# A change to a kernel

A Trainium2 kernel in raw Bass. Each change is traced through the code before it is run; then its result is given, and at the end why.

## The inputs

From the reference program:

~~~python
D_MODEL = 2048
BATCH = 1
SEQ = 512
DEPTH = 1
DEC_BATCH = 8
DEC_SEQ = 1
PAST_LEN = 2048
PAGE_SIZE = 128
HEAD_DIM = 64
D_RWKV = D_MODEL // 2
D_ATT = D_MODEL - D_RWKV
D_MIX = D_RWKV + D_ATT
N_RWKV_HEADS = D_RWKV // HEAD_DIM
N_ATT_HEADS = D_ATT // HEAD_DIM
LORA_W = 96
LORA_A = 96
SHIFT_W = 3 * D_RWKV + LORA_W + LORA_A
D_IN = SHIFT_W + D_RWKV + 4 * D_ATT
DIL_PATTERNS = ((128, 1), (512, 4), (2048, 16))
WIN_MAX = max(w for w, _ in DIL_PATTERNS)
BLK = 128
RMS_EPS = 1e-6
GN_EPS = 64e-5
L2_EPS = 1e-12
kernel_name = 'rwkv7_dilated_swa_parallel_heads_step'
_drawn_inputs = setup_inputs
def setup_inputs(seed: int = 0) -> dict:
    key = jax.random.key(seed)
    ks = jax.random.split(key, 24)
    f32 = jnp.float32
    buf = min(WIN_MAX, PAST_LEN)
    nrm = lambda k, shape, s: s * jax.random.normal(k, shape, f32)
    return {
        'x_prompt': nrm(ks[0], (BATCH, SEQ, D_MODEL), 1.0),
        'x_sample': nrm(ks[1], (DEC_BATCH, DEC_SEQ, D_MODEL), 1.0),
        'state_wkv': nrm(ks[2], (DEC_BATCH, N_RWKV_HEADS, HEAD_DIM, HEAD_DIM), 0.3),
        'state_shift': nrm(ks[3], (DEC_BATCH, SHIFT_W), 1.0),
        'cache_k_win': nrm(ks[4], (DEC_BATCH, buf, N_ATT_HEADS, HEAD_DIM), 1.0),
        'cache_v_win': nrm(ks[5], (DEC_BATCH, buf, N_ATT_HEADS, HEAD_DIM), 1.0),
        'norm_w': 1.0 + nrm(ks[6], (D_MODEL,), 0.05),
        'w_in': nrm(ks[7], (D_MODEL, D_IN), D_MODEL ** -0.5),
        'mu_shift': jax.random.uniform(ks[8], (SHIFT_W,), f32, 0.0, 1.0),
        'w0': jax.random.uniform(ks[9], (D_RWKV,), f32, -2.5, 0.5),
        'w_up': nrm(ks[10], (LORA_W, D_RWKV), 0.5 * LORA_W ** -0.5),
        'a0': nrm(ks[11], (D_RWKV,), 0.5),
        'a_up': nrm(ks[12], (LORA_A, D_RWKV), 0.5 * LORA_A ** -0.5),
        'k_k': 0.85 + nrm(ks[13], (D_RWKV,), 0.05),
        'k_a': 1.0 + nrm(ks[14], (D_RWKV,), 0.05),
        'r_k': nrm(ks[15], (N_RWKV_HEADS, HEAD_DIM), 0.1),
        'gn_w': 1.0 + nrm(ks[16], (D_RWKV,), 0.05),
        'gn_b': nrm(ks[17], (D_RWKV,), 0.05),
        'q_norm': 1.0 + nrm(ks[18], (HEAD_DIM,), 0.05),
        'k_norm': 1.0 + nrm(ks[19], (HEAD_DIM,), 0.05),
        'w_out': nrm(ks[20], (D_MIX, D_MODEL), D_MIX ** -0.5),
    }
def setup_inputs(seed=0):
    import zlib
    import numpy as np
    out = dict(_drawn_inputs(seed))
    spreads = {}
    factors = {'k_k': 3.301, 'gn_w': 2.974, 'gn_b': 3.022, 'q_norm': 8.0}
    for name, (base, spread) in spreads.items():
        noise = np.random.default_rng([zlib.crc32(name.encode()), seed]).standard_normal(out[name].shape)
        drawn = base * np.exp(spread * noise) if base else spread * noise
        out[name] = __import__('jax').numpy.asarray(drawn.astype(out[name].dtype))
    for name, factor in factors.items():
        out[name] = (out[name] * factor).astype(out[name].dtype)
    return out
~~~

## The kernel

This version passes the check below. Parts that the changes do not touch are left out, as marked.

~~~python
from contextlib import ExitStack
import numpy as np
import concourse.bass as bass
from concourse import mybir
from concourse.alu_op_type import AluOpType as ALU
ACT = mybir.ActivationFunctionType
F32 = mybir.dt.float32
F32R = mybir.dt.float32r
D = 2048
T = 512
NB = 8
TT = T + NB
HT = TT // 2
HD = 64
DR = D // 2
NH = DR // HD
PAIRS = NH // 2
KT = D // 128
LORA = 96
SHIFT = 3 * DR + 2 * LORA
DIN = SHIFT + DR + 4 * DR
OFF_A = (0, DR, 2 * DR, SHIFT)
OFF_B = tuple(SHIFT + DR * (1 + j) for j in range(4))
# ... lines 24 to 39 left out
ROW_MU = ROW_NW + KT
# ... lines 41 to 71 left out
    mult = multiplicity(dist)
# ... lines 73 to 82 left out
    at, n = {}, 0
    for k, v in table.items():
        at[k] = (n, n + v.shape[1])
# ... lines 86 to 89 left out
class Steps:
    def __init__(self, names, ahead=True):
# ... lines 92 to 94 left out
        self.index = {k: j for j, k in enumerate(names)}
        assert len(self.index) == self.n
        self.turn = 0
    def at(self, i, name):
        return i * self.n + (self.first + self.index[name] + 1)
    def start(self, i):
        return i * self.n + self.first
    def one(self, name):
        assert self.names[self.turn % self.n] == name, (self.names[self.turn % self.n], name)
        self.turn += 1
        return 1
# ... lines 106 to 120 left out
UNITS = 4 * KT
# ... lines 122 to 126 left out
JS = [(h, b) for b in range(QB) for h in range(2)]
# ... lines 128 to 131 left out
OWN = 3 * KT
# ... lines 133 to 142 left out
    out, at = {}, 0
# ... lines 144 to 147 left out
def build(nc, x_prompt, x_sample, state_wkv, state_shift, cache_k, cache_v, norm_w, w_in, mu_shift,
# ... lines 149 to 164 left out
    with ExitStack() as ctx:
        def sb(name, shape, dt=F32):
            return ctx.enter_context(nc.sbuf_tensor(name, shape, dt))
        def sem(name):
            return ctx.enter_context(nc.semaphore(name))
        XH = sb("XH", [128, KT, TT], F32R)
        XL = sb("XL", [128, KT, TT], F32R)
# ... lines 172 to 184 left out
        def bc(a, n):
            return a.unsqueeze(1).to_broadcast([a.shape[0], n, a.shape[1]])
        s_const, s_rows, s_srow = sem("const_landed"), sem("param_rows_landed"), sem("shift_rows_landed")
        s_ident, s_nrow = sem("ident_landed"), sem("norm_rows_landed")
        s_xt = [sem(f"x_landed{t}") for t in range(5)]
        s_w = [sem(f"w_landed{j}") for j in range(4)]
        s_lu = sem("lora_up_landed")
        s_hi, s_lo = sem("half_rounded"), sem("half_rest")
        s_half, s_evac = sem("half_multiplied"), sem("tile_evacuated")
        s_zero = sem("pair_buffers_zeroed")
        p_pe, p_act, p_dve, p_pool = sem("pro_pe"), sem("pro_act"), sem("pro_dve"), sem("pro_pool")
        a_pe, a_act, a_dve, a_pool = sem("a_pe"), sem("a_act"), sem("a_dve"), sem("a_pool")
        b_pe, b_act, b_dve, b_pool = sem("b_pe"), sem("b_act"), sem("b_dve"), sem("b_pool")
        c_pe, c_act, c_dve, c_pool, c_hi = sem("c_pe"), sem("c_act"), sem("c_dve"), sem("c_pool"), sem("c_pool_hi")
        s_passed = sem("waits_passed")
        a_mix, b_sq = sem("a_token_shift"), sem("b_squares")
        o_ltail, o_tail, o_state, o_mix = sem("lora_tail_out"), sem("tail_out"), sem("state_out"), sem("mix_out")
        o_k, o_v, o_skv = sem("k_out"), sem("v_out"), sem("sample_kv_out")
        s_krow, s_vrow = sem("k_row_landed"), sem("v_row_landed")
        s_kc, s_vc = sem("k_cache_landed"), sem("v_cache_landed")
# ... lines 205 to 211 stand in the diff
        XTOK = pro.take(5, D)
        ROWT = pro.take(128)
        SROW = pro.take(SHIFT)
        SSQ = pro.take(16)
        SQJ = pro.take(D)
        ROWN, NWC = pro.take(128), pro.take(KT)
        aa = Arena(AREN, ARENA_N)
        TW, AD = aa.take(TT), aa.take(TT)
        LU = aa.take(2, 128)
        S0 = aa.take(8, HD)
        z_at, z_end = aa.pos, aa.pos + 4 * (TT + 1)
        Z = aa.take(4, TT + 1)
        PAR, PGN, SSP = aa.take(NPV - 2), aa.take(2), aa.take(3, NB)
        m3_at = aa.pos
        M3 = aa.take(3, TT)
        A_, GG, BON = aa.take(TT), aa.take(TT), aa.take(TT)
        DCS = aa.take(NB)
        GL, G = aa.take(NC), aa.take(NC)
        mixo_end = aa.pos + TT
        BT, KTL = aa.take(TT), aa.take(T)
# ... lines 232 to 267 left out
        ZB = Z[:, :, 1:TT + 1]
# ... lines 269 to 276 left out
        KN, GGB = ba.take(TT), ba.take(TT)
# ... lines 278 to 298 left out
        DVE_P = Steps(["zrow", "bias", "pn", "xn4", "xn0", "f4", "xn1", *xg("f", 0), "xn2", *xg("f", 1), "xn3", *xg("f", 2),
# ... lines 300 to 309 left out
        ACT_A = Steps(["ksq", "sgw", "sga", "sgg", "tail", "e1", "e2", "ln", "rn", "g", "dcs", "vec",
# ... lines 311 to 325 left out
        POOL_A = Steps(["gate", "zf"])
        nj = len(JS)
        two_on = lambda s, j: [f"{s}{j + 2}"] if j + 2 < nj else []
# ... lines 329 to 331 left out
        ACT_B = Steps(["ln", "rn", "tokk", "tokv", "stok", "sgg", "ex0", "ex1",
                       *[x for j in range(nj) for x in [f"tp{j}"] + two_on("ex", j)], "sex", "pwc", "avc"])
        DVE_B = Steps(["kn", "qn", "sl",
                       *[x for t in range(3) for x in (f"pr{t}", f"rd{t}")],
                       "mx0", "mx1", *[x for j in range(nj) for x in [f"pm{j}", f"rz{j}", f"pn{j}"] + two_on("mx", j)],
                       "gate", "smx", "spm", "srz", "spn", "mixp", "mixs"])
# ... lines 338 to 344 left out
        def group_b(i):
            return i * 2 + (1 + 2 * PAIRS)
        GROUP_C = 1 + 4 * PAIRS
# ... lines 348 to 351 left out
        turned_s = XTOK[:, 4, 0:KT * NB].rearrange("p (k c) -> p k c", k=KT)
        def load_half(sp, g, k, src):
            if not (isinstance(g, int) and 4 * g + k < 4):
                sp.wait_ge(s_hi, g * 4 + (k - 3))
                sp.wait_ge(s_lo, g * 4 + (k - 3))
            sp.dma_start(WR[:, k % 4, :, 0:src.shape[2]], src).then_inc(s_w[k % 4], 16)
        def round_half(act, g, k, M=128):
            act.wait_ge(s_w[k % 4], (g + (k // 4 + 1)) * 16)
            place = (4 * g + k) % 3
            if 4 * g + k >= 3:
                act.wait_ge(s_half, g * 4 + (k - 2))
            act.activation(WH[:, place, :, 0:M], WR[:, k % 4, :, 0:M], ACT.Copy).then_inc(s_hi, 1)
        def rest_half(pool, g, k, M=128):
# ... lines 365 to 367 left out
            if 4 * g + k >= 3:
                pool.wait_ge(s_half, g * 4 + (k - 2))
# ... lines 370 to 373 left out
        def multiply_unit(pe, g, u, M=128, at=None):
            t, kt, k = u // KT, u % KT, u // 8 if at is None else at
# ... lines 376 to 381 left out
            for n, (w, x) in enumerate(((WH, XH), (WH, XL), (WL, XH))):
                for hf in range(2):
                    mm = pe.matmul(acc[0:M, hf, 0:HT], w[:, (4 * g + k) % 3, j, 0:M], x[:, kt, hf * HT:(hf + 1) * HT],
                                   start=(kt == 0 and n == 0), stop=(kt == KT - 1 and n == 2))
            if u % 8 == 7:
                mm.then_inc(s_half, 1)
        def evacuate(act, g, t, dst, M=128, at=None):
            act.wait_ge(s_half, g * 4 + (2 * t + 2 if at is None else at + 1))
# ... lines 390 to 395 left out
        def act_feed(act, span, g, name, dst, ahead=True):
            for u in span[name]:
                if u % 8 == 1:
                    round_half(act, g, u // 8 + 2)
                if u % KT == KT - 1:
                    evacuate(act, g, u // KT, dst(u // KT))
# ... lines 402 to 422 left out
        P_ = {k: PAR[:, j:j + 1] for j, k in enumerate(PV[:NPV - 2])}
        eps_rms, eps_gn, ln_back = BIAS[:, 0:1], BIAS[:, 1:2], BIAS[:, 2:3]
        def w_half(off, i, k):
            cols = w_view[:, :, off:off + DR].rearrange("p t (i c) -> p t i c", i=PAIRS)
            return cols[:, 8 * (k % 2):8 * (k % 2) + 8, i, :]
        @block.sync
        def _(sp):
# ... lines 430 to 432 left out
            sp.dma_start(ROWN[0:KT, :], norm_w.rearrange("(i c) -> i c", c=128)).then_inc(s_nrow, 16)
# ... lines 434 to 437 left out
            for k in range(4):
                load_half(sp, 0, k, lora_half(k))
# ... lines 440 to 448 left out
            for j, v in enumerate((q_norm, k_norm)):
# ... lines 450 to 454 left out
            for s, n in ((o_tail, 32), (o_state, 32), (o_mix, 16), (o_sst, 16), (o_k, 16), (o_v, 16), (o_skv, 32),
                         (s_krow, 16), (s_vrow, 16), (c_dve, 2), (c_pe, 2), (o_y[0], 32), (o_y[1], 32)):
                sp.sem_inc(s, n)
            for k in range(8):
                load_half(sp, group_a(0), k, w_half(OFF_A[k // 2], 0, k))
# ... lines 460 to 476 left out
            for i in range(1, PAIRS):
                for k in range(8):
                    load_half(sp, group_a(i), k, w_half(OFF_A[k // 2], i, k))
                    if k == 2 and i > 1:
                        states(i - 1)
                        states_out(i - 2)
                    if k == 3:
                        lora_up(i)
            def cache_room():
                sp.wait_ge(a_pe, PE_A.at(PAIRS - 1, "st"))
                sp.wait_ge(a_dve, DVE_A.at(PAIRS - 1, "s3"))
                sp.wait_ge(o_vec, 32 * PAIRS)
                sp.wait_ge(o_sst, done(0, PAIRS, 16))
                sp.wait_ge(o_state, done(0, PAIRS, 32))
                sp.wait_ge(o_tail, done(0, PAIRS, 32))
            def caches(i, parts=(0, 1)):
                for n in parts:
                    dst, view, s = ((KC, kc_view, s_kc), (VC, vc_view, s_vc))[n]
                    if i > 0:
                        if n == 0:
                            sp.wait_ge(b_dve, DVE_B.at(i - 1, "pr2"))
                        else:
                            sp.wait_ge(b_pe, PE_B.at(i - 1, "av"))
                    cols = view.rearrange("s b (i c) -> s b i c", i=PAIRS)
                    sp.dma_start(dst[:, 0, :, :], cols[WIN - 128:WIN, :, i, :]).then_inc(s, 16)
# ... lines 502 to 515 stand in the diff
            sp.dma_start(CB, const_b).then_inc(s_cb, 16)
            caches(0)
# ... lines 518 to 524 stand in the diff
            caches(PAIRS - 1, (0,))
            for k in range(2):
                load_half(sp, GROUP_C, k, wo_half(0, (0, 2)[k]))
            caches(PAIRS - 1, (1,))
            for k in range(2, 4):
                load_half(sp, GROUP_C, k, wo_half(0, (1, 3)[k - 2]))
            def x_again(m, t):
                cols = xp.rearrange("p t (m u c) -> p t m u c", u=2, c=128)
                scol = xs.rearrange("b (m u c) -> b m u c", u=2, c=128)
# ... lines 534 to 543 stand in the diff
                sp.dma_start(XL[:, a:b, :].bitcast(F32), mt[:, a:b, :]).then_inc(s_mt[q], 16)
            sp.wait_ge(b_pe, PE_B.start(PAIRS))
            sp.wait_ge(b_act, ACT_B.start(PAIRS))
            sp.wait_ge(b_dve, DVE_B.start(PAIRS))
            for t in range(2):
                x_again(0, t)
            for m in range(1, D // 256):
                for k in range(3 if m == 1 else 0, 4):
                    load_half(sp, m + GROUP_C, k, wo_half(m, k))
                for t in range(2):
                    x_again(m, t)
        @block.gpsimd
        def _(pool):
            pool.sem_inc(a_pool, POOL_A.n)
            pool.sem_inc(b_pool, POOL_B.n)
            def rest_x(name, full, low, high):
                pool.wait_ge(p_act, ACT_P.at(0, f"hi{name}"))
                pool.tensor_tensor(low, full, high.bitcast(F32), ALU.subtract)\
                    .then_inc(p_pool, POOL_P.one(f"lo{name}"))
            rest_x("4", turned_s, XL[:, :, T:TT], XH[:, :, T:TT])
            for t in range(2):
# ... lines 565 to 570 left out
            def pair_a(i, g, ahead=True):
# ... lines 572 to 574 left out
                pool.wait_ge(a_act, ACT_A.at(i, "sgg"))
                pool.tensor_tensor(GG, GG, Z[:, 3, 1:TT + 1], ALU.mult).then_inc(a_pool, POOL_A.one("gate"))
# ... lines 577 to 580 left out
                for name in PE_A.names[PE_A.index["tokb"]:]:
                    feed(name)
            for i in range(0, PAIRS - 1):
                pair_a(i, group_a(i + 1))
            pair_a(PAIRS - 1, group_b(0))
            def pair_b(i, g, span):
                def feed(name):
                    pool_feed(pool, span, g, name)
                feed("ssum")
                pool.wait_ge(b_dve, DVE_B.at(i, "sl"))
                pool.sem_inc(s_passed, 1)
                pool.wait_ge(s_cb, 16)
                for h in range(2):
                    bt = pool.tensor_scalar(BTB[:, h, :], cb["dist"], SL[:, h:h + 1], 1.0, ALU.mult, ALU.mult)
                bt.then_inc(b_pool, POOL_B.one("bt"))
                pool.tensor_scalar(BTS[0:16, :], cb["sdist"][0:16, :], SSL[0:16, :], 1.0, ALU.mult, ALU.mult)\
                    .then_inc(b_pool, POOL_B.one("bts"))
                for name in PE_B.names[1:]:
                    feed(name)
            for i in range(0, PAIRS - 1):
                pair_b(i, group_b(i + 1), span_b if i < PAIRS - 2 else span_short)
# ... lines 602 to 608 stand in the diff
                    pool.wait_ge(c_act, 1)
                pool.tensor_tensor(XL[:, k, :], XL[:, k, :].bitcast(F32), XH[:, k, :].bitcast(F32),
                                   ALU.subtract).then_inc(c_pool, 1)
                if k in (9, 13):
                    rest_half(pool, GROUP_C, 2 + (k == 13))
                if k == 14:
                    rest_half(pool, GROUP_C, 4)
            for m in range(1, D // 256):
                for k in range(1 if m == 1 else 0, 4):
                    rest_half(pool, m + GROUP_C, k)
        @block.tensor
        def _(pe):
            pe.sem_inc(a_pe, PE_A.n)
            pe.sem_inc(b_pe, PE_B.n)
            pe.wait_ge(s_ident, 16)
            pe.wait_ge(s_nrow, 16)
            pe.transpose(HB[:, 3, 0:KT], ROWN[0:KT, :], ident[0:KT, 0:KT]).then_inc(p_pe, PE_P.one("nrow"))
            pe.wait_ge(p_dve, DVE_P.at(0, "xn4"))
            for k in range(KT):
                tr = pe.transpose(HB[:, 0, NB * k:NB * (k + 1)], XTOK[0:NB, 4, 128 * k:128 * (k + 1)], ident[0:NB, 0:NB])
            tr.then_inc(p_pe, PE_P.one("x4"))
            done_with = ["f4", *[f"f{t}{q}" for t, q in groups]]
            for n, (t, q) in enumerate(groups, 1):
# ... lines 632 to 638 left out
            for k in range(KT):
# ... lines 640 to 652 left out
            for u in range(KT, 2 * KT):
                multiply_unit(pe, 0, u, LORA)
            for u in range(UNITS):
                if u == 2 * KT:
# ... lines 657 to 665 left out
            def pair_a(i, g):
# ... lines 667 to 673 left out
                for j, act_in in enumerate((TW, AD)):
# ... lines 675 to 696 left out
                for v, src in enumerate((M3[:, 0], None, KP, M3[:, 2], KK, KKA)):
# ... lines 698 to 701 left out
                def grams(c, banks):
                    for src, vec in enumerate((BT, KTL)):
# ... lines 704 to 737 left out
                for l in range(1, last):
                    for h, bank in (("a", 0), ("b", 2)):
# ... lines 740 to 744 left out
                        pe.sem_inc(s_passed, 1)
# ... lines 746 to 750 left out
                    for h, bank_y, bank_x in (("a", 1, 0), ("b", 3, 2)):
# ... lines 752 to 754 left out
                        pe.sem_inc(s_passed, 1)
# ... lines 756 to 767 left out
                for h, bank in (("a", 0), ("b", 1)):
                    pe.wait_ge(a_dve, DVE_A.at(i, f"x{last - 1}{h}"))
                    pe.sem_inc(s_passed, 1)
# ... lines 771 to 775 left out
                for h, bank in (("a", 2), ("b", 3)):
# ... lines 777 to 780 left out
                    pe.sem_inc(s_passed, 1)
# ... lines 782 to 846 left out
            pair_a(PAIRS - 1, group_b(0))
            def mix_unit(n):
                t, kt = n // 8 % 2, n // 16 * 8 + n % 8
                pe.wait_ge(c_pool, kt + 1)
                multiply_unit(pe, GROUP_C, t * KT + kt, at=n // 8)
            def pair_b(i, g, span, last_one=False):
                def fill(name):
                    pe_fill(pe, span, g, name)
                    if last_one and name in BEHIND_LAST:
# ... lines 856 to 858 left out
                pe.wait_ge(b_dve, DVE_B.start(i))
# ... lines 860 to 865 left out
                pe.wait_ge(b_act, ACT_B.at(i, "ln"))
                pe.wait_ge(b_dve, DVE_B.at(i, "kn"))
# ... lines 868 to 870 left out
                for t in range(QB):
                    mm = pe.transpose(HB[:, 1, 128 * t:128 * (t + 1)], ZB[:, 2, 128 * t:128 * (t + 1)], ident)
# ... lines 873 to 875 left out
                pe.transpose(HB[0:NB, 2, 128:256], ZB[:, 2, T:TT], ident).then_inc(b_pe, PE_B.one("stok"))
                fill("stok")
                pe.wait_ge(b_dve, DVE_B.at(i, "qn"))
                pe.wait_ge(b_act, ACT_B.at(i, "tokv"))
# ... lines 880 to 884 left out
                def score(b):
                    n = 128 * (b + 1)
                    pe.wait_ge(b_dve, DVE_B.at(i, f"mx{2 * b - 1}" if b else "pr2"))
# ... lines 888 to 893 left out
                for b in range(QB):
                    if b + 1 < QB:
                        score(b + 1)
                    for h in range(2):
                        j = 2 * b + h
                        pe.wait_ge(b_dve, DVE_B.at(i, f"pn{j}"))
                        pe.wait_ge(b_act, ACT_B.at(i, f"tp{j - 1}" if j else "stok"))
# ... lines 901 to 904 left out
                    pe.wait_ge(b_act, ACT_B.at(i, f"tp{2 * b + 1}"))
# ... lines 906 to 913 left out
                pe.wait_ge(b_dve, DVE_B.at(i, f"pn{nj - 1}"))
                at = 0
                for t, n in enumerate(TS):
# ... lines 917 to 920 left out
                pe.wait_ge(b_dve, DVE_B.at(i, "spn"))
                pe.sem_inc(s_passed, 1)
                at = 0
                for t, n in enumerate(TS):
# ... lines 925 to 928 left out
                pe.wait_ge(b_act, ACT_B.at(i, "pwc"))
                pe.wait_ge(s_vc, (i + 1) * 48)
                pe.wait_ge(s_vrow, done(1, i, 16))
                for t, n in enumerate(TS):
# ... lines 933 to 937 left out
                pe.wait_ge(b_act, ACT_B.at(i, "avc"))
                pe.sem_inc(s_passed, 1)
# ... lines 940 to 945 left out
            for i in range(0, PAIRS - 1):
                pair_b(i, group_b(i + 1), span_b if i < PAIRS - 2 else span_short)
            pair_b(PAIRS - 1, group_b(PAIRS - 1), span_own, last_one=True)
            def by_token(m, t):
                pe.wait_ge(s_evac, m * 2 + (2 * GROUP_C + t + 1))
# ... lines 951 to 954 left out
            def out_pair(m, first=False):
                if first:
                    for n in (*range(LAST_UNITS, 23), *range(24, 31), 23, 31):
                        mix_unit(n)
                    pe.wait_ge(b_dve, DVE_B.start(PAIRS))
                    by_token(m, 0)
                else:
                    for u in range(2 * KT):
                        multiply_unit(pe, m + GROUP_C, u)
                        if u == 5:
                            by_token(m - 1, 1)
                        if u == KT + 5:
# ... lines 967 to 972 left out
        def _(act):
            act.sem_inc(a_act, ACT_A.n)
            act.sem_inc(b_act, ACT_B.n)
            act.wait_ge(p_dve, DVE_P.at(0, "bias"))
            act.preload_act_table_set("natural_log_exp_and_others")
# ... lines 978 to 1005 left out
            round_half(act, 0, 0, LORA)
            round_half(act, 0, 1, LORA)
            round_x(3)
            round_half(act, 0, 2, LORA)
            round_half(act, 0, 3, LORA)
            act.wait_ge(p_dve, DVE_P.at(0, "lz"))
            evacuate(act, 0, 0, two(ZL[0:LORA, 0, 1:TT + 1]), LORA)
            round_half(act, group_a(0), 0)
            round_half(act, group_a(0), 1)
            evacuate(act, 0, 1, two(ZL[0:LORA, 1, 1:TT + 1]), LORA)
            for k in range(1, 8):
                round_half(act, group_a(0), k + 1)
# ... lines 1018 to 1034 left out
            round_half(act, group_a(0), 9)
            act.wait_ge(o_ltail, 32)
            def pair_a(i, g, z_next, then_b=False):
                def feed(name):
                    act_feed(act, span_a, g, name, z_next)
                if i == 0:
                    act.preload_act_table(ACT.Sigmoid)
# ... lines 1042 to 1045 left out
                act.activation(two(SGW), HB[:, 0:2, 0:HT], ACT.Sigmoid, bias=P_["w0"]).then_inc(a_act, ACT_A.one("sgw"))
                act.activation(two(A_), HB[:, 2:4, 0:HT], ACT.Sigmoid, bias=P_["a0"]).then_inc(a_act, ACT_A.one("sga"))
                act.wait_ge(s_evac, group_a(i) * 2 + 4)
                act.wait_ge(a_dve, DVE_A.start(i))
                act.activation(GG, Z[:, 3, 1:TT + 1], ACT.Sigmoid).then_inc(a_act, ACT_A.one("sgg"))
# ... lines 1051 to 1053 left out
                act.preload_act_table_set("natural_log_exp_and_others")
# ... lines 1055 to 1138 left out
                if not then_b:
                    act.preload_act_table(ACT.Sigmoid)
# ... lines 1141 to 1144 left out
            def next_a(i):
                def dst(s):
                    if s == 0:
                        act.wait_ge(a_pool, POOL_A.at(i, "gate"))
# ... lines 1149 to 1151 left out
            def squares(i):
                act.wait_ge(s_evac, group_b(i) * 2 + 2)
# ... lines 1154 to 1156 left out
                    act.wait_ge(a_dve, DVE_A.at(PAIRS - 1, "bon"))
                    act.wait_ge(a_pe, PE_A.at(PAIRS - 1, "vec"))
                for j in range(2):
                    sq = act.activation(SQ[:, j, :], ZB[:, j, :], ACT.Square)
                sq.then_inc(b_sq, 1)
            pair_a(0, group_a(1), next_a(0))
            for i in range(1, PAIRS - 1):
                pair_a(i, group_a(i + 1), next_a(i))
            pair_a(PAIRS - 1, group_b(0), next_a(PAIRS - 1), then_b=True)
            mix_out(PAIRS - 1)
            def pair_b(i, g, span, fills=True):
                def dst(s):
                    if s == 0:
                        act.wait_ge(b_dve, DVE_B.at(i, "qn"))
                        act.wait_ge(b_pe, PE_B.at(i, "stok"))
                    if s == 3 and fills:
                        act.wait_ge(b_dve, DVE_B.at(i, "gate"))
                    return two(ZB[:, s, :])
                def feed(name):
                    act_feed(act, span, g, name, dst, ahead=True)
# ... lines 1177 to 1184 stand in the diff
                    ln = act.activation(two(LN[:, j, :]), HB[:, 2 * j:2 * j + 2, 0:HT], ACT.Ln, bias=eps_rms)
                ln.then_inc(b_act, ACT_B.one("ln"))
                act.wait_ge(b_act, ACT_B.at(i, "ln"))
                for j in range(2):
                    rn = act.activation(RNB[:, j, :], LN[:, j, :], ACT.Exp, scale=-0.5)
                rn.then_inc(b_act, ACT_B.one("rn"))
                feed("ssum")
                tokens = (("tokk", 0, KTOK, kp_view, o_k), ("tokv", 1, VTOK, vp_view, o_v))
                for name, bank, dstk, view, o in tokens:
                    act.wait_ge(b_pe, PE_B.at(i, name))
                    act.wait_ge(o, done(0, i, 16))
                    act.activation(dstk.rearrange("p a b -> p (a b)"), HB[:, bank, :], ACT.Copy)\
                       .then_inc(b_act, ACT_B.one(name))
                act.wait_ge(b_pe, PE_B.at(i, "stok"))
                act.wait_ge(o_skv, done(0, i, 32))
                act.wait_ge(s_krow, done(0, i, 16))
                act.wait_ge(s_vrow, done(0, i, 16))
                act.activation(SKV[0:NB, :, :].rearrange("p a b -> p (a b)"), HB[0:NB, 2, 0:256], ACT.Copy)\
                   .then_inc(b_act, ACT_B.one("stok"))
                feed("tokv")
                feed("stok")
                act.wait_ge(b_act, ACT_B.at(i, "stok"))
                if not isinstance(i, int) or i > 0:
                    act.wait_ge(b_dve, DVE_B.start(i))
                    act.wait_ge(b_pe, PE_B.start(i))
# ... lines 1210 to 1223 stand in the diff
                    act.activation(EE[:, j % 2, 0:n], SC2[:, j % 2, 0:n], ACT.Exp, scale=-1.0, bias=MX[:, j:j + 1])\
                       .then_inc(b_act, ACT_B.one(f"ex{j}"))
                feed("s0")
                for j in range(2):
                    exps(j)
                for j, (h, b) in enumerate(JS):
                    n = 128 * (b + 1)
                    if h == 0 and b + 1 < QB:
                        feed(f"s{b + 1}")
                    act.wait_ge(b_pe, PE_B.at(i, f"t{j}"))
                    act.activation(PTR[:, j % 2, 0:n], HB[:, 2, 0:n], ACT.Copy).then_inc(b_act, ACT_B.one(f"tp{j}"))
                    if j + 2 < nj:
                        exps(j + 2)
                    feed(f"t{j}")
                    if h == 1:
                        feed(f"o{b}")
                    if not fills and j == 3:
# ... lines 1241 to 1247 stand in the diff
                feed("sct")
                act.wait_ge(b_pe, PE_B.at(i, "pwt"))
# ... lines 1250 to 1255 stand in the diff
                act.wait_ge(b_pe, PE_B.at(i, "av"))
                act.activation(PRF[:, 0:256], HB[:, 0, 0:256], ACT.Copy).then_inc(b_act, ACT_B.one("avc"))
                feed("av")
                feed("avt")
                act.wait_ge(b_dve, DVE_B.at(i, "mixs"))
                act.dma_start(mix_d[DR:D, :].rearrange("(i p) t -> i p t", p=128)[i], MIXB).then_inc(o_mix, 16)
            act.wait_ge(a_pe, PE_A.start(PAIRS))
            act.wait_ge(a_dve, DVE_A.start(PAIRS))
# ... lines 1264 to 1270 stand in the diff
            act.wait_ge(b_pe, PE_B.start(PAIRS))
            act.wait_ge(b_dve, DVE_B.start(PAIRS))
            def store(m):
                yv = yp.rearrange("p t (m u c) -> p t m u c", u=2, c=128)
                ysv = ys.rearrange("b (m u c) -> b m u c", u=2, c=128)
                for t in range(2):
                    act.wait_ge(c_dve, m * 2 + (t + 3))
                    act.dma_start(yv[:, :, m, t, :], YO[:, t, :, :]).then_inc(o_y[t], 16)
                    act.dma_start(ysv[:, m, t, :], YOS[0:NB, t, :]).then_inc(o_y[t], 16)
            def out_pair(m, first=False, more=True):
                def tile_to(t):
                    act.wait_ge(c_pe, m * 2 + (t + 1))
                    return two(YT[:, t, :])
                if not first:
                    round_half(act, m + GROUP_C, 2)
                    store(m - 1)
                    round_half(act, m + GROUP_C, 3)
                evacuate(act, m + GROUP_C, 0, tile_to(0), at=2 if first else None)
                if more:
                    if not first:
                        round_half(act, m + GROUP_C, 4)
                    round_half(act, m + GROUP_C, 5)
                evacuate(act, m + GROUP_C, 1, tile_to(1))
# ... lines 1294 to 1301 left out
        def _(dve):
            dve.sem_inc(a_dve, DVE_A.n)
            dve.sem_inc(b_dve, DVE_B.n)
# ... lines 1305 to 1322 left out
            dve.tensor_copy(NWC, HB[:, 3, 0:KT]).then_inc(p_dve, DVE_P.one("pn"))
            normed(4)
            normed(0)
            dve.wait_ge(p_dve, DVE_P.at(0, "pn"))
            dve.wait_ge(p_pe, PE_P.at(0, "x4"))
            dve.tensor_tensor(turned_s, HB[:, 0, 0:KT * NB].rearrange("p (k c) -> p k c", k=KT),
                              NWC.unsqueeze(2).to_broadcast([128, KT, NB]), ALU.mult).then_inc(p_dve, DVE_P.one("f4"))
# ... lines 1330 to 1364 left out
            def shift(i, g):
# ... lines 1366 to 1376 left out
                for s, mu in enumerate(("mu_r", "mu_k", "mu_v")):
# ... lines 1378 to 1380 left out
            def pair_a(i, next_shift=True):
                def after(name):
                    dve.wait_ge(a_dve, DVE_A.at(i, name))
# ... lines 1384 to 1394 left out
                after("t1")
                dve.scalar_tensor_tensor(out=KP, in0=T1, scalar=1.0, in1=M3[:, 1], op0=ALU.add, op1=ALU.mult)\
                   .then_inc(a_dve, DVE_A.one("kp"))
                after("kp")
                dve.scalar_tensor_tensor(out=T1, in0=M3[:, 0], scalar=P_["r_k"], in1=KP, op0=ALU.mult, op1=ALU.mult)\
                   .then_inc(a_dve, DVE_A.one("prod"))
                after("scan")
# ... lines 1402 to 1406 left out
                after("lc0")
# ... lines 1408 to 1421 left out
                after("kk")
                dve.tensor_tensor(AR[:, :, 0, :], by_chunk(KK), E1[:, :, 0:C], ALU.mult).then_inc(a_dve, DVE_A.one("at"))
                dve.tensor_tensor(KKA, KK, A_, ALU.mult).then_inc(a_dve, DVE_A.one("kka"))
                after("kka")
# ... lines 1426 to 1435 left out
                def first_xt(h, c):
                    xth = XT[:, four(h), :]
                    after(f"g{c + 1}1")
# ... lines 1439 to 1443 left out
                    after(f"xtm{h}")
                    dve.tensor_tensor(xth, bc(ca["ident64"], 4), xth, ALU.subtract).then_inc(a_dve, DVE_A.one(f"xt0{h}"))
                def first_x(h):
# ... lines 1447 to 1451 left out
                    after(f"xm{h}")
                    dve.tensor_tensor(xh, bc(ca["ident64"], 4), xh, ALU.subtract).then_inc(a_dve, DVE_A.one(f"x0{h}"))
                for c, banks in enumerate(((2, 3), (0, 1), (2, 3), (1, 2))):
# ... lines 1455 to 1479 left out
                def state(c):
                    dve.wait_ge(a_pe, PE_A.at(i, f"s{c}"))
                    total = HB[:, 2, 0:128]
                    if c:
                        dve.tensor_tensor(SUM, total, S[:, c - 1, :], ALU.add).then_inc(a_dve, DVE_A.one(f"ss{c}"))
                        after(f"ss{c}")
# ... lines 1486 to 1498 left out
                after("vm")
                dve.tensor_reduce(V8, VM.rearrange("p c v -> p v c"), mybir.AxisListType.X, ALU.add)\
                   .then_inc(a_dve, DVE_A.one("v8"))
                after("v8")
                dve.wait_ge(s_sst, i * 16 + 16)
                dve.tensor_tensor(PX, S0, row(kk), ALU.mult).then_inc(a_dve, DVE_A.one("p1"))
                after("p1")
                dve.tensor_reduce(SA8, PX, mybir.AxisListType.X, ALU.add).then_inc(a_dve, DVE_A.one("sa"))
                dve.tensor_tensor(S1, S0, row(w), ALU.mult).then_inc(a_dve, DVE_A.one("sw"))
                after("sw")
                state(1)
                dve.tensor_tensor(PX, col(SA8), row(kka), ALU.mult).then_inc(a_dve, DVE_A.one("p2"))
                after("p2")
                dve.tensor_tensor(S1, S1, PX, ALU.subtract).then_inc(a_dve, DVE_A.one("sb"))
                after("sb")
                dve.tensor_tensor(PX, col(V8), row(kq), ALU.mult).then_inc(a_dve, DVE_A.one("p3"))
                after("p3")
                state(2)
                dve.tensor_tensor(S1, S1, PX, ALU.add).then_inc(a_dve, DVE_A.one("sc"))
                after("sc")
                dve.tensor_tensor(PX, S1, row(r), ALU.mult).then_inc(a_dve, DVE_A.one("p4"))
                after("p4")
                dve.tensor_reduce(Y8, PX, mybir.AxisListType.X, ALU.add).then_inc(a_dve, DVE_A.one("ry"))
                after("ry")
# ... lines 1523 to 1528 left out
                if next_shift:
                    shift(i + 1, group_a(i + 1))
                dve.wait_ge(a_act, ACT_A.at(i, "yrs"))
                dve.scalar_tensor_tensor(out=YC, in0=YC, scalar=PGN[:, 0:1], in1=Y, op0=ALU.mult, op1=ALU.mult)\
                   .then_inc(a_dve, DVE_A.one("yn"))
                after("yn")
                dve.scalar_tensor_tensor(out=YC, in0=YC, scalar=PGN[:, 1:2], in1=BON, op0=ALU.add, op1=ALU.add)\
                   .then_inc(a_dve, DVE_A.one("yb"))
                after("yb")
                dve.wait_ge(a_pool, POOL_A.at(i, "gate"))
                dve.tensor_tensor(MIXO, YC, GG, ALU.mult).then_inc(a_dve, DVE_A.one("ym"))
            shift(0, group_a(0))
            for i in range(0, PAIRS - 1):
                pair_a(i)
            pair_a(PAIRS - 1, next_shift=False)
            dve.wait_ge(a_pe, PE_A.start(PAIRS))
            dve.wait_ge(a_act, ACT_A.start(PAIRS))
            dve.wait_ge(a_dve, DVE_A.start(PAIRS))
            dve.wait_ge(o_sst, done(0, PAIRS, 16))
            dve.wait_ge(o_state, done(0, PAIRS, 32))
            dve.wait_ge(o_tail, done(0, PAIRS, 32))
# ... lines 1550 to 1556 stand in the diff
                dve.wait_ge(b_act, ACT_B.start(i))
                dve.wait_ge(b_pool, POOL_B.start(i))
                dve.wait_ge(b_dve, DVE_B.start(i))
                dve.wait_ge(b_act, ACT_B.at(i, "rn"))
                dve.scalar_tensor_tensor(out=KN, in0=ZB[:, 1, :], scalar=QW[:, 1:2], in1=RNB[:, 1, :],
                                         op0=ALU.mult, op1=ALU.mult).then_inc(b_dve, DVE_B.one("kn"))
                dve.scalar_tensor_tensor(out=QN, in0=ZB[:, 0, :], scalar=QW[:, 0:1], in1=RNB[:, 0, :],
                                         op0=ALU.mult, op1=ALU.mult).then_inc(b_dve, DVE_B.one("qn"))
                dve.wait_ge(s_cb, 16)
                dve.tensor_copy(SL, cb["slope"].rearrange("p (i h) -> p i h", h=2)[:, i, :])
                dve.tensor_copy(SSL[0:16, :], cb["sslope"].rearrange("p (i o) -> p i o", o=1)[0:16, i, :])\
                   .then_inc(b_dve, DVE_B.one("sl"))
                dve.wait_ge(b_pe, PE_B.at(i, "qb"))
                dve.wait_ge(s_kc, (i + 1) * 48)
                for t, n in enumerate(TS):
                    if t:
                        after(f"rd{t - 1}")
                    if t == 1:
                        dve.wait_ge(s_krow, done(1, i, 16))
                    dve.tensor_tensor(PR[0:n, :, :].rearrange("p b c -> p (b c)"),
                                      KC[0:n, t, :, :].rearrange("p b c -> p (b c)"), HBF[0:n, 0:NB * 128], ALU.mult)\
                       .then_inc(b_dve, DVE_B.one(f"pr{t}"))
                    after(f"pr{t}")
                    dve.tensor_reduce(SCO[0:n, t, :], PR[0:n, :, :].rearrange("p b (h d) -> p (b h) d", h=2),
                                      mybir.AxisListType.X, ALU.add).then_inc(b_dve, DVE_B.one(f"rd{t}"))
                def largest(j):
# ... lines 1583 to 1588 left out
                    if j >= 2:
                        dve.wait_ge(b_act, ACT_B.at(i, f"ex{j - 2}"))
                    dve.sem_inc(s_passed, 1)
                    dve.tensor_tensor_reduce(out=SC2[:, j % 2, 0:n], in0=HB[:, j % 2, 0:n],
                                             in1=BTB[:, h, T - n:T], scale=-1.0, scalar=3e38,
                                             op0=ALU.add, op1=ALU.min, accum_out=MX[:, j:j + 1])\
                       .then_inc(b_dve, DVE_B.one(f"mx{j}"))
                largest(0)
                largest(1)
                for j, (h, b) in enumerate(JS):
                    n = 128 * (b + 1)
                    dve.wait_ge(b_act, ACT_B.at(i, f"ex{j}"))
                    if j >= 2:
                        dve.wait_ge(b_pe, PE_B.at(i, f"t{j - 2}"))
                    dve.tensor_tensor_reduce(out=PP[:, j % 2, 0:n], in0=EE[:, j % 2, 0:n], in1=cb["mult"][:, T - n:T],
                                             scale=1.0, scalar=0.0, op0=ALU.mult, op1=ALU.add,
                                             accum_out=ZS[:, j:j + 1]).then_inc(b_dve, DVE_B.one(f"pm{j}"))
                    after(f"pm{j}")
                    dve.reciprocal(RZ[:, j:j + 1], ZS[:, j:j + 1]).then_inc(b_dve, DVE_B.one(f"rz{j}"))
                    after(f"rz{j}")
                    dve.tensor_scalar(PP[:, j % 2, 0:n], PP[:, j % 2, 0:n], RZ[:, j:j + 1], None, ALU.mult)\
# ... lines 1610 to 1617 stand in the diff
                dve.tensor_tensor_reduce(out=SS_[0:16, :], in0=HB[0:16, 0, 0:NS], in1=BTS[0:16, :], scale=-1.0,
                                         scalar=3e38, op0=ALU.add, op1=ALU.min, accum_out=SMX[0:16, 0:1])\
                   .then_inc(b_dve, DVE_B.one("smx"))
                dve.wait_ge(b_act, ACT_B.at(i, "sex"))
                dve.tensor_tensor_reduce(out=SP_[0:16, :], in0=SE[0:16, :], in1=cb["smult"][0:16, :], scale=1.0,
                                         scalar=0.0, op0=ALU.mult, op1=ALU.add, accum_out=SMX[0:16, 1:2])\
                   .then_inc(b_dve, DVE_B.one("spm"))
                after("spm")
                dve.reciprocal(SMX[0:16, 2:3], SMX[0:16, 1:2]).then_inc(b_dve, DVE_B.one("srz"))
# ... lines 1627 to 1632 stand in the diff
                dve.wait_ge(b_pe, PE_B.at(i, "avt"))
                for h in range(2):
                    rows = slice(HD * h, HD * (h + 1))
                    ms = dve.tensor_tensor(MIXB[rows, T:TT], HB[rows, 1, h:256:34],
# ... lines 1637 to 1643 stand in the diff
            for m in range(0, D // 256):
                for t in range(2):
                    dve.wait_ge(c_pe, m * 2 + (t + 3))
                    dve.wait_ge(s_xr[t], (m + 1) * 32)
                    dve.wait_ge(o_y[t], done(0, m, 32))
                    dve.tensor_tensor(YO[:, t, :, :].rearrange("p a b -> p (a b)"), HB[:, 2 * t, :],
                                      XR[:, t, :, :].rearrange("p a b -> p (a b)"), ALU.add)
                    dve.tensor_tensor(YOS[0:NB, t, :], HB[0:NB, 2 * t + 1, 0:128], XRS[0:NB, t, :], ALU.add)\
                       .then_inc(c_dve, 1)
_INS = ["x_prompt", "x_sample", "state_wkv", "state_shift", "cache_k_win", "cache_v_win", "norm_w", "w_in",
        "mu_shift", "w0", "w_up", "a0", "a_up", "k_k", "k_a", "r_k", "gn_w", "gn_b", "q_norm", "k_norm", "w_out"]
_OUTS = [(1, T, D), (NB, 1, D), (1, NH, HD, HD), (1, SHIFT), (1, T, NH, HD), (1, T, NH, HD),
         (NB, NH, HD, HD), (NB, SHIFT), (NB, 1, NH, HD), (NB, 1, NH, HD)]
def kernel(**inputs):
    import concourse.bacc as bacc
    from concourse.bass_utils import run_bass_kernel_spmd
    nc = bacc.Bacc("TRN2", target_bir_lowering=False, num_devices=1)
    arrays = {f"in_{name}": np.ascontiguousarray(inputs[name]) for name in _INS}
    arrays["in_const_a"] = np.concatenate(list(CONST_A.values()), axis=1)
    arrays["in_const_b"] = np.concatenate(list(CONST_B.values()), axis=1)
    args = [nc.dram_tensor(k, a.shape, mybir.dt.from_np(a.dtype), kind="ExternalInput").ap()
            for k, a in arrays.items()]
    args += [nc.dram_tensor(f"out_{i}", shape, F32, kind="ExternalOutput").ap() for i, shape in enumerate(_OUTS)]
# ... lines 1667 to 1669 left out
~~~

## The check

Each version is built for the chip and then run in the instruction-level simulator with its race detector on. The run must end, and the outputs must be finite and agree with the reference within bounds. A version can fail by a data race, a semaphore race, a deadlock, NaN or inf, wrong values, a read of memory that it has not written, or a refusal by the build. The simulator fills memory that was never written with NaN and refuses most reads of bytes that still belong to an earlier tile.

## Change 1, to the kernel above

~~~diff
--- before.py
+++ after.py
@@ -205,7 +205,8 @@
         s_cb = sem("const_b_landed")
         o_vec, s_rv = sem("sample_vectors_out"), sem("sample_vectors_landed")
         s_sst, o_sst = sem("sample_state_landed"), sem("sample_state_out")
-        s_mt = [sem(f"mix_landed{q}") for q in range(3)]
+        s_mt = [sem(f"mix_landed{q}") for q in range(4)]
+        s_last_gate = sem("last_gate")
         s_xr = [sem(f"x_again{j}") for j in range(2)]
         o_y = [sem(f"y_out{j}") for j in range(2)]
         pro = Arena(AREN, ARENA_N)
@@ -502,14 +503,15 @@
                     sp.dma_start(dst[0:96, 1, :, :], cols[WIN - 512:WIN - 128:4, :, i, :]).then_inc(s, 16)
                     sp.dma_start(dst[0:96, 2, :, :], cols[0:WIN - 512:16, :, i, :]).then_inc(s, 16)
             def group_b_on(i):
-                for k in range(3, 8):
+                for k in range(4, 8):
                     load_half(sp, group_b(i), k, w_half(OFF_B[k // 2], i, k))
-                for k in range(3):
+                for k in range(4):
                     load_half(sp, group_b(i), 8 + k, w_half(OFF_B[k // 2], i + 1, k))
             for k in range(3):
                 load_half(sp, group_b(0), k, w_half(OFF_B[k // 2], 0, k))
             states(PAIRS - 1)
             states_out(PAIRS - 2)
+            load_half(sp, group_b(0), 3, w_half(OFF_B[1], 0, 3))
             group_b_on(0)
             states_out(PAIRS - 1)
             cache_room()
@@ -518,7 +520,7 @@
             for i in range(1, PAIRS - 1):
                 group_b_on(i)
                 caches(i)
-            for k in range(3, 8):
+            for k in range(4, 8):
                 load_half(sp, group_b(PAIRS - 1), k, w_half(OFF_B[k // 2], PAIRS - 1, k))
             wo_half = lambda m, k: (wo_view.rearrange("p t (m u c) -> p t m u c", u=2, c=128)
                                     [:, 8 * (k % 2):8 * (k % 2) + 8, m, k // 2, :])
@@ -534,10 +536,11 @@
                 sp.wait_ge(c_dve, done(0, m, 2))
                 sp.dma_start(XR[:, t, :, :], cols[:, :, m, t, :]).then_inc(s_xr[t], 16)
                 sp.dma_start(XRS[0:NB, t, :], scol[:, m, t, :]).then_inc(s_xr[t], 16)
-            sp.wait_ge(s_half, 4 * GROUP_C)
             mt = mix_d.rearrange("(t p) c -> p t c", p=128)
-            for q, (a, b, pairs) in enumerate(((0, KT // 2, 0), (KT // 2, KT - 1, PAIRS - 1), (KT - 1, KT, PAIRS))):
-                if q == 2:
+            for q, (a, b, pairs) in enumerate(((0, 2, 0), (2, KT // 2, 0), (KT // 2, KT - 1, PAIRS - 1),
+                                              (KT - 1, KT, PAIRS))):
+                sp.wait_ge(s_half, 4 * GROUP_C - (q < 2))
+                if q == 3:
                     for k in range(3):
                         load_half(sp, 1 + GROUP_C, k, wo_half(1, k))
                 sp.wait_ge(o_mix, done(0, PAIRS + pairs, 16))
@@ -602,7 +605,7 @@
             pair_b(PAIRS - 1, group_b(PAIRS - 1), span_own)
             for k in range(KT):
                 if k < KT - 1:
-                    pool.wait_ge(s_mt[0 if k < KT // 2 else 1], 16)
+                    pool.wait_ge(s_mt[0 if k < 2 else 1 if k < KT // 2 else 2], 16)
                     pool.tensor_copy(XH[:, k, :], XL[:, k, :].bitcast(F32)).then_inc(c_hi, 1)
                     pool.wait_ge(c_hi, k + 1)
                 else:
@@ -1177,8 +1180,12 @@
                 def gates():
                     act.preload_act_table(ACT.Sigmoid)
                     act.wait_ge(s_evac, group_b(i) * 2 + 4)
-                    act.activation(GGB, ZB[:, 3, :], ACT.Sigmoid).then_inc(b_act, ACT_B.one("sgg"))
-                    act.preload_act_table_set("natural_log_exp_and_others")
+                    sgg = act.activation(GGB, ZB[:, 3, :], ACT.Sigmoid)
+                    if fills:
+                        sgg.then_inc(b_act, ACT_B.one("sgg"))
+                        act.preload_act_table_set("natural_log_exp_and_others")
+                    else:
+                        sgg.then_inc(s_last_gate, 1)
                 act.wait_ge(b_dve, DVE_B.start(i))
                 act.wait_ge(b_pe, PE_B.at(i, "ssum"))
                 for j in range(2):
@@ -1210,14 +1217,14 @@
                 act.dma_start(KC[96:97, 1, :, :], SKV[0:NB, 0, :]).then_inc(s_krow, 16)
                 if fills:
                     gates()
+                else:
+                    act.sem_inc(b_act, ACT_B.one("sgg"))
                 act.dma_start(VC[96:97, 1, :, :], SKV[0:NB, 1, :]).then_inc(s_vrow, 16)
                 for name, bank, dstk, view, o in tokens:
                     act.dma_start(view.rearrange("p t (i c) -> p t i c", i=PAIRS)[:, :, i, :], dstk).then_inc(o, 16)
                 act.dma_start(ks_view.rearrange("b (i c) -> b i c", i=PAIRS)[:, i, :], SKV[0:NB, 0, :]).then_inc(o_skv, 16)
                 act.dma_start(vs_view.rearrange("b (i c) -> b i c", i=PAIRS)[:, i, :], SKV[0:NB, 1, :]).then_inc(o_skv, 16)
                 feed("qb")
-                if not fills:
-                    gates()
                 def exps(j):
                     n = 128 * (JS[j][1] + 1)
                     act.wait_ge(b_dve, DVE_B.at(i, f"mx{j}"))
@@ -1241,7 +1248,6 @@
                         round_half(act, GROUP_C, 2)
                 if not fills:
                     round_half(act, GROUP_C, 3)
-                    round_half(act, GROUP_C, 4)
                 act.wait_ge(b_dve, DVE_B.at(i, "smx"))
                 act.activation(SE[0:16, :], SS_[0:16, :], ACT.Exp, scale=-1.0, bias=SMX[0:16, 0:1])\
                    .then_inc(b_act, ACT_B.one("sex"))
@@ -1250,6 +1256,9 @@
                 for t, n in enumerate(TS):
                     pw = act.activation(PW[0:n, t, :], HB[0:n, 1, 16 * t:16 * (t + 1)], ACT.Copy)
                 pw.then_inc(b_act, ACT_B.one("pwc"))
+                if not fills:
+                    gates()
+                    round_half(act, GROUP_C, 4)
                 feed("pwt")
                 if fills:
                     squares(i + 1)
@@ -1264,7 +1273,7 @@
             for i in range(0, PAIRS - 1):
                 pair_b(i, group_b(i + 1), span_b if i < PAIRS - 2 else span_short)
             pair_b(PAIRS - 1, group_b(PAIRS - 1), span_own, fills=False)
-            act.wait_ge(s_mt[2], 16)
+            act.wait_ge(s_mt[3], 16)
             act.activation(XH[:, KT - 1, :], XL[:, KT - 1, :].bitcast(F32), ACT.Copy).then_inc(c_act, 1)
             for s, n in ((o_k, 16), (o_v, 16), (o_skv, 32)):
                 act.wait_ge(s, done(0, PAIRS, n))
@@ -1550,7 +1559,7 @@
             dve.tensor_scalar(QW[:, 0:1], PT[:, ROW_QK:ROW_QK + 1], HD ** -0.5, None, ALU.mult)
             dve.tensor_copy(QW[:, 1:2], PT[:, ROW_QK + 1:ROW_QK + 2]).then_inc(s_zero, 1)
             dve.wait_ge(s_zero, 2)
-            def pair_b(i):
+            def pair_b(i, last_one=False):
                 def after(name):
                     dve.wait_ge(b_dve, DVE_B.at(i, name))
                 dve.wait_ge(b_pe, PE_B.start(i))
@@ -1610,8 +1619,11 @@
                        .then_inc(b_dve, DVE_B.one(f"pn{j}"))
                     if j + 2 < nj:
                         largest(j + 2)
-                dve.wait_ge(b_act, ACT_B.at(i, "sgg"))
-                dve.tensor_tensor(GGB, GGB, ZB[:, 3, :], ALU.mult).then_inc(b_dve, DVE_B.one("gate"))
+                if last_one:
+                    dve.sem_inc(b_dve, DVE_B.one("gate"))
+                else:
+                    dve.wait_ge(b_act, ACT_B.at(i, "sgg"))
+                    dve.tensor_tensor(GGB, GGB, ZB[:, 3, :], ALU.mult).then_inc(b_dve, DVE_B.one("gate"))
                 dve.wait_ge(b_pe, PE_B.at(i, "sct"))
                 dve.wait_ge(b_pool, POOL_B.at(i, "bts"))
                 dve.sem_inc(s_passed, 1)
@@ -1627,6 +1639,10 @@
                 after("srz")
                 dve.tensor_scalar(SPN[0:16, :], SP_[0:16, :], SMX[0:16, 2:3], None, ALU.mult)\
                    .then_inc(b_dve, DVE_B.one("spn"))
+                if last_one:
+                    dve.wait_ge(s_last_gate, 1)
+                    dve.tensor_tensor(GGB, GGB, ZB[:, 3, :], ALU.mult).then_inc(s_last_gate, 1)
+                    dve.wait_ge(s_last_gate, 2)
                 dve.wait_ge(b_pe, PE_B.at(i, f"o{QB - 1}"))
                 dve.wait_ge(o_mix, done(PAIRS, i, 16))
                 dve.tensor_tensor(MIXB[:, 0:T], HB[:, 3, :], GGB[:, 0:T], ALU.mult).then_inc(b_dve, DVE_B.one("mixp"))
@@ -1637,7 +1653,7 @@
                                            GGB[rows, T:TT], ALU.mult)
                 ms.then_inc(b_dve, DVE_B.one("mixs"))
             for i in range(0, PAIRS):
-                pair_b(i)
+                pair_b(i, last_one=(i == PAIRS - 1))
             dve.wait_ge(o_mix, done(PAIRS, PAIRS, 16))
             for s, n in ((o_k, 16), (o_v, 16), (o_skv, 32)):
                 dve.wait_ge(s, done(0, PAIRS, n))
~~~

### Trace

1. Hunks in order.
 - `s_mt` grows to four semaphores, and `s_last_gate` is new.
 - sync: `group_b_on` loads halves 4..7 and 8..11 instead of 3..7 and 8..10. Half 3 of `group_b(0)` is loaded separately, and the last-pair loop starts at 4.
 - sync: the mix loads split into kt ranges 0:2, 2:8, 8:15 and 15:16. The `s_half` wait is `4 * GROUP_C - (q < 2)`.
 - gpsimd: the `s_mt` index becomes 0, 1 or 2.
 - scalar: in the last pair the gate's sigmoid counts on `s_last_gate`. It moves behind "pwc", without reloading the log/exp table.
 - scalar: `act.sem_inc(b_act, ACT_B.one("sgg"))` stands in for the old count. `round_half(act, GROUP_C, 4)` moves behind the gate. The last chunk waits on `s_mt[3]`.
 - vector: `pair_b` takes `last_one`. The last pair issues `dve.sem_inc(b_dve, DVE_B.one("gate"))` where the product was, and the product moves behind "spn" on `s_last_gate`.

2. Weight loads. PAIRS is 8, so `group_b(i)` is 2i+17 and `GROUP_C` is 33. Each `group_b` group spans 8 halves.
 - First trip: after halves 0..2 and the states, half 3 is loaded, then 4..7, then 8..11 with sources of pair 1. No half is skipped or loaded twice.
 - Middle trip i=3: half 11 waits for `s_hi` and `s_lo` at 4g+8, that is, half 7 rounded. `act_feed` rounds half 7 at u=41, while that group is multiplied in `pair_b(2)`. Does anything there need a transfer queued behind half 11? `caches(3)` is behind it, but only pair 3 needs `s_kc` at 192. `caches(2)` was issued before. No cycle appears.
 - Last trip i=6 loads halves 0..3 of `group_b(7)`; the loop `range(4, 8)` completes it. Slot k%4 still receives one load per round, so `s_w` counts stay right.

3. Mix loads. All halves before group C count 4*33 = 132. The half that raises `s_half` from 131 to 132 is u=56..63, with kt = 8..15. Chunks q=0 and q=1 write `XL` kt 0..7 after 131, when the last reader of those kt has completed. The Trainium skill states that matmuls complete in program order. Chunks 2 and 3 still wait for 132. On Pool, `XH` k=0,1 wait on `s_mt[0]`, k=2..7 on `s_mt[1]`, k=8..14 on `s_mt[2]`; k=15 is ACT's with `s_mt[3]`. Each semaphore has one DMA and one value, 16. Overwriting `XH` for k<8 inherits the 131 wait, so this split closes.

4. ACT's bare increment. Could `act.sem_inc(b_act, ...)` overtake "stok"? The printed `act.wait_ge(b_act, ACT_B.at(i, "stok"))` stands in front of it, so the "stok" activation has landed. The next counted activation is "ex0", issued later. In the last pair `gates()` does not call `ACT_B.one`, so the name order stok, sgg, ex0 holds. This increment is ordered.

5. The moved sigmoid. It waits for `s_evac` at 31*2+4 = 66. Formerly it ran after `feed("qb")`, so that evacuation is already earlier on ACT. `GGB` was last read by pair 6's mix, covered by `act.wait_ge(b_dve, DVE_B.start(i))`. After it only Copy activations are printed in the last pair, and the Trainium skill on ScalarE tables says copy is in every set. Leaving the sigmoid set active is harmless. Could it deadlock? DVE waits for `s_last_gate` only after issuing "spn"; PE passes "spn" and produces "pwt"; ACT copies "pwc" and runs the gate. The chain runs forward.

6. `round_half(act, GROUP_C, 4)` needs `s_half` at 134 and the load of half 0 of group 34. It formerly ran before "sex", with the same needs. Loading half 3 of that group needs `s_hi` 136, reached by C3, which still precedes "sex". The exact positions of PE's mix units are left out, but a later round asks nothing new of them.

7. DVE's bare increment. The loop's names end "pm7", "rz7", "pn7", and "gate" comes next, since nj=8. For j=7 the code issues `dve.tensor_scalar(PP[:, j % 2, 0:n], ...)` with `.then_inc(b_dve, ... pn7)`; `if j + 2 < nj` is false at 9 < 8; then comes `dve.sem_inc(b_dve, DVE_B.one("gate"))`. Is there an `after("pn7")` between them? None is printed, and the diff shows these lines adjacent. The removed block took `dve.wait_ge(b_act, ...sgg)` and an engine instruction whose increment came at its own completion, behind pn7 in the FIFO.

8. Values: let V be `DVE_B.at(7, "pn7")`. After "rz7" has completed, `b_dve` is V-1. The scaling of `PP[:, 1, 0:512]` is dispatched and in flight. The Trainium skill on PSUM says a sequencer instruction waits only for prior instructions to be dispatched, and an increment on it is not a completion signal. The bare increment can therefore lift `b_dve` to V before pn7's own increment arrives.

9. Who waits at V? PE, for j=7: `pe.wait_ge(b_dve, DVE_B.at(i, f"pn{j}"))`, ahead of transposing `PP[:, 1]`. That wait can now be met by either increment. If by the bare one, PE reads `PP` while DVE still writes it. Earlier bare increments on DVE inside the pairs go to `s_passed`, not to a semaphore that names a result, so they do not have this shape.

10. The moved product: DVE waits for 1 on `s_last_gate` (ACT's completion), multiplies, increments to 2, and waits for 2 before "mixp". ACT increments once and DVE once, in a fixed order. The product's accesses to `GGB` and `ZB[:, 3]` are finished before "mixs", so the group-C wait on `DVE_B.start(PAIRS)` covers them.

11. Forecast: loads, chunks and the late gate are ordered. The unguarded increment of `b_dve` beside pn7's pending one lets PE's wait for V be met by two different increments. It is present on each run at the last pair, and is expected to be reported as a semaphore race, with the overlapping access to `PP` as its consequence.

Verdict before the run: it fails with a semaphore race (chance of passing: 17 in 100).

### Result

The version failed with a semaphore race.

~~~text
SemaphoreRace: PE (I-13442) waits for semaphore $130 b_dve >= 425, which can be met by DVE (I-20158) (incremented it to 423), DVE (I-19892) (incremented it to 424), DVE (I-19894) (incremented it to 425) and also by DVE (I-20158) (incremented it to 423), DVE (I-19892) (incremented it to 424), DVE (I-19895) (incremented it to 426): on hardware the wait may pass after either.
~~~

## Trying a fix

Steps 7 to 9 found it. 425 is `DVE_B.at(7, "pn7")`, I-19894's completion; I-19895 is the bare `"gate"` increment, 426. The repair has to order `"gate"` behind pn7's completion. ACT's bare `"sgg"` increment already follows a wait for "stok".

~~~diff
--- before.py
+++ after.py
@@ -1621,4 +1621,5 @@
                         largest(j + 2)
                 if last_one:
+                    after(f"pn{nj - 1}")
                     dve.sem_inc(b_dve, DVE_B.one("gate"))
                 else:
~~~

With the wait, the 426 increment is ordered after every increment that PE's wait for 425 counts, so it can no longer stand in for pn7. No count moves, and pn7 is already issued, so the wait cannot deadlock. What remains is a fault the first one hid: the 131 wait on the split mix loads, the fourth early half, or the late gate. Their orders hold where printed, though PE's last mix units are left out. Chance of passing: 88 in 100.

The patched version passed the check.

The run confirms that one wait in front of the bare "gate" increment clears the race, and no second fault appeared in the simulator; the patched version was not run on a chip. It cures the fault and keeps the whole change. Ordering the increment behind pn7's completion was not the only possible repair: an increment ordered after PE's waits for 425 would be safe too. It gives up only issuing that increment while pn7 is in flight. The pass does not prove the split mix loads, the fourth early half or the late gate separately.

## Why change 1 failed

The rule is the one that step 8 cites: a sequencer instruction waits only for the dispatch of earlier engine instructions, so its increment is not a completion signal. Before the change, the gate count sat on a `tensor_tensor`, an engine instruction behind pn7 in VectorE's strict FIFO, which counts at its own completion. A chip would be exposed too: PE could read `PP` while DVE still writes it (not run).

The trace in hindsight. The forecast was right. Steps 7 to 9 decided it, and they hold.

Step 9 takes the reader to be the transpose of `PP[:, 1]`, whose lines are left out. The message does not say whether I-13442 is the loop's wait or the later `pe.wait_ge(b_dve, DVE_B.at(i, f"pn{nj - 1}"))`; both ask for the same count. Step 6 leaves the positions of PE's mix units open because those lines are left out too.

The patched version's pass covers the load regrouping, the split mix transfers, the 131 wait and the late sigmoid together, and for the simulator only. The trace named no second fault.

To carry over. When a change replaces an engine instruction's counted completion by a bare `sem_inc` on the same semaphore, check each wait on that semaphore that the bare increment could help to meet. For a wait that does not count it, the increment must be ordered after that wait, or after the increments that the wait counts. Waiting first for the engine's last count on that semaphore is one way, as ACT's "stok" wait does here and as DVE lacked for "pn7".
